# A change to a kernel

A Trainium2 kernel in Tile. Each change is traced through the code before it is run; then its result is given, and at the end why.

## The inputs

From the reference program:

~~~python
D_MODEL = 2048
BATCH = 1
SEQ = 256
DEPTH = 2
HEAD_DIM = 64
RWKV_HEADS = 16
NSA_HEADS = 16
D_RWKV = RWKV_HEADS * HEAD_DIM
D_NSA = NSA_HEADS * HEAD_DIM
D_MIX = D_RWKV + D_NSA
DECAY_LORA = 96
AAA_LORA = 96
MV_LORA = 64
GATE_LORA = 256
GN_EPS = 64e-5
NSA_KV_HEADS = 4
NSA_KV = NSA_KV_HEADS * HEAD_DIM
CMP_BLOCK = 32
CMP_STRIDE = 16
CMP_HIDDEN = 256
SEL_BLOCK = 64
N_SELECT = 8
WINDOW = 512
Q_BLOCK = 128
ROPE_THETA = 10000.0
NEG = -1e30
FORCE = 1e4
D_FF = 4 * D_MODEL
LN_EPS = 1e-5
DN_ALPHA = (2 * DEPTH) ** 0.25
DN_BETA = (8 * DEPTH) ** -0.25
RWKV_COLS = 3 * D_RWKV + DECAY_LORA + AAA_LORA + GATE_LORA
NSA_COLS = D_NSA + 6 * NSA_KV + 3 * NSA_HEADS
IN_COLS = RWKV_COLS + NSA_COLS
kernel_name = "hymba_rwkv7_nsa_deepnorm_adaln"
_drawn_inputs = setup_inputs
def setup_inputs(seed: int = 0) -> dict:
    key = jax.random.key(seed)
    keys = iter(jax.random.split(key, 40))
    nrm = lambda shape, s: jax.random.normal(next(keys), shape, jnp.float32) * s
    unif = lambda shape, lo, hi: jax.random.uniform(next(keys), shape, jnp.float32, lo, hi)
    L, D = DEPTH, D_MODEL
    return {
        "x": nrm((BATCH, SEQ, D), 1.0),
        "c": nrm((BATCH, D), 1.0),
        "w_ada": nrm((L, D, 6 * D), 0.2 * D ** -0.5),
        "b_ada": nrm((L, 6 * D), 0.02),
        "w_in": nrm((L, D, IN_COLS), D ** -0.5),
        "rwkv_mu": unif((L, RWKV_COLS), 0.0, 1.0),
        "rwkv_w0": unif((L, D_RWKV), -6.5, -1.5),
        "rwkv_w2": nrm((L, DECAY_LORA, D_RWKV), 0.5 * DECAY_LORA ** -0.5),
        "rwkv_a0": nrm((L, D_RWKV), 0.1),
        "rwkv_a2": nrm((L, AAA_LORA, D_RWKV), 0.5 * AAA_LORA ** -0.5),
        "rwkv_g2": nrm((L, GATE_LORA, D_RWKV), GATE_LORA ** -0.5),
        "rwkv_k_k": 0.85 + nrm((L, D_RWKV), 0.05),
        "rwkv_k_a": 1.0 + nrm((L, D_RWKV), 0.05),
        "rwkv_r_k": nrm((L, RWKV_HEADS, HEAD_DIM), 0.1),
        "rwkv_lnx_g": 1.0 + nrm((L, D_RWKV), 0.05),
        "rwkv_lnx_b": nrm((L, D_RWKV), 0.02),
        "rwkv_v0": nrm((L - 1, D_RWKV), 0.1),
        "rwkv_v1": nrm((L - 1, D_RWKV, MV_LORA), D_RWKV ** -0.5),
        "rwkv_v2": nrm((L - 1, MV_LORA, D_RWKV), 0.5 * MV_LORA ** -0.5),
        "nsa_cmp_pos": nrm((L, 2, CMP_BLOCK, HEAD_DIM), 0.1),
        "nsa_cmp_w1": nrm((L, 2, CMP_BLOCK * HEAD_DIM, CMP_HIDDEN), (CMP_BLOCK * HEAD_DIM) ** -0.5),
        "nsa_cmp_w2": nrm((L, 2, CMP_HIDDEN, HEAD_DIM), CMP_HIDDEN ** -0.5),
        "w_out": nrm((L, D_MIX, D), DN_BETA * D_MIX ** -0.5),
        "ln1_g": 1.0 + nrm((L, D), 0.05),
        "ln1_b": nrm((L, D), 0.02),
        "mlp_w1": nrm((L, D, D_FF), D ** -0.5),
        "mlp_w2": nrm((L, D_FF, D), DN_BETA * D_FF ** -0.5),
        "ln2_g": 1.0 + nrm((L, D), 0.05),
        "ln2_b": nrm((L, D), 0.02),
    }
def setup_inputs(seed=0):
    import zlib
    import numpy as np
    out = dict(_drawn_inputs(seed))
    spreads = {}
    factors = {'rwkv_w2': 8.0,
     'rwkv_a0': 6.341,
     'rwkv_k_k': 6.233,
     'rwkv_k_a': 5.112,
     'rwkv_lnx_g': 5.844,
     'rwkv_lnx_b': 8.0,
     'rwkv_v0': 8.0,
     'nsa_cmp_pos': 5.565}
    for name, (base, spread) in spreads.items():
        noise = np.random.default_rng([zlib.crc32(name.encode()), seed]).standard_normal(out[name].shape)
        drawn = base * np.exp(spread * noise) if base else spread * noise
        out[name] = __import__('jax').numpy.asarray(drawn.astype(out[name].dtype))
    for name, factor in factors.items():
        out[name] = (out[name] * factor).astype(out[name].dtype)
    return out
~~~

## The kernel

This version passes the check below. Parts that the changes do not touch are left out, as marked.

~~~python
import math
from contextlib import ExitStack
import numpy as np
import concourse.bacc as bacc
import concourse.bass as bass
import concourse.tile as tile
from concourse import mybir
from concourse.bass_utils import run_bass_kernel_spmd
FT = mybir.dt.float32
FR = mybir.dt.float32r
I32 = mybir.dt.int32
AF = mybir.ActivationFunctionType
OP = mybir.AluOpType
PSUM = bass.MemoryType.PSUM
D, T, NL, FF = 2048, 256, 2, 8192
ALPHA = float((2 * NL) ** 0.25)
LN_EPS, GN_EPS = 1e-5, 64e-5
NEG = -1e30
NC_CMP = 15
LAM = -0.5 * math.exp(-0.5)
PAIRS = [(4 * (2 * (j // 4)) + j % 4, 4 * (2 * (j // 4) + 1) + j % 4) for j in range(8)]
VOFF, _o = {}, 0
# ... lines 23 to 26 left out
NV = _o
# ... lines 28 to 33 left out
NCST = _o
def constants():
    f = np.float32
    c = np.zeros((128, NCST), f)
    def put(n, v):
        o, w = COFF[n]
        c[:, o:o + w] = v
# ... lines 41 to 46 left out
    rot = np.zeros((128, 128), f)
# ... lines 48 to 54 left out
    put("cos", np.tile(np.cos(ang).T, (4, 1)))
    put("sin", np.tile(np.sin(ang).T, (4, 1)))
# ... lines 57 to 65 left out
    hi = (p[:, None] // 64 == np.arange(2)[None]).astype(f)
# ... lines 67 to 70 left out
def lay_out(a):
# ... lines 72 to 81 left out
    RW, NB = 3520, 3520 + 1024
# ... lines 83 to 87 left out
    rk = lambda p: list(range(p * 128, p * 128 + 128)) + list(range(1024 + p * 128, 1024 + p * 128 + 128))
# ... lines 89 to 99 left out
    def normal(w):
        l, k, n = w.shape
        return w.reshape(l, k // 1024, 8, 128, n // 128, 128).transpose(0, 4, 1, 3, 2, 5).reshape(l, -1, 128, 1024)
    def kout(w, g):
        l, k, n = w.shape
        return w.reshape(l, k // (128 * g), g, 128, n).transpose(0, 1, 3, 2, 4).reshape(l, -1, 128, g * n)
    win = [kout(w[..., :1024], 1), np.concatenate([kout(w[:1, :, 1024:1536], 2), normal(w[1:, :, 1024:1536])], 0),
           normal(w[..., 1536:3584]), kout(w[..., 3584:4096], 2), normal(w[..., 4096:])]
# ... lines 108 to 114 left out
    out["w2"] = np.concatenate([normal(w[:, g * 2048:(g + 1) * 2048]) for g in range(4)], 1)
    ch = lambda v: v.reshape(NL, -1, 128).transpose(0, 2, 1)
    vec = np.zeros((NL, 128, NV), f)
    def put(n, v, l=slice(None)):
        o, wd = VOFF[n]
        vec[l, :, o:o + wd] = v
# ... lines 121 to 123 left out
    put("mu", ch(mu))
    for n, s in (("w0", "w0"), ("a0", "a0"), ("kk", "k_k"), ("ka", "k_a"), ("rk", "r_k"), ("lg", "lnx_g"), ("lb", "lnx_b")):
        put(n, ch(a["rwkv_" + s].reshape(NL, -1)))
    put("v0", a["rwkv_v0"].reshape(8, 128).T, 1)
# ... lines 128 to 133 left out
    out["g2"] = np.ascontiguousarray(a["rwkv_g2"].reshape(NL, 2, 128, 8, 128).transpose(0, 3, 2, 1, 4)).reshape(NL, 8, 128, 256)
    out["v1"] = np.ascontiguousarray(a["rwkv_v1"].reshape(8, 128, 64).transpose(1, 0, 2)).reshape(128, 512)
    out["v2"] = np.ascontiguousarray(a["rwkv_v2"].reshape(64, 1024))
    out["cw1"] = np.ascontiguousarray(a["nsa_cmp_w1"].reshape(NL, 2, 4, 4, 128, 256).transpose(0, 1, 2, 4, 3, 5)).reshape(NL, 2, 4, 128, 1024)
    out["cw2"] = np.ascontiguousarray(a["nsa_cmp_w2"].reshape(NL, 2, 2, 128, 64).transpose(0, 3, 1, 2, 4)).reshape(NL, 128, 256)
    pos = a["nsa_cmp_pos"].reshape(NL, 2, 16, 2, 64).transpose(0, 4, 1, 3, 2).reshape(NL, 64, 64)
    out["pos"] = np.concatenate([pos, pos], 1)
    return {k: np.ascontiguousarray(v, dtype=f) for k, v in out.items()}
def tile_trunk(tc, ap, outT, dbg=None):
    nc = tc.nc
    V, A, G, PE, SY = nc.vector, nc.scalar, nc.gpsimd, nc.tensor, nc.sync
    with ExitStack() as ctx:
        sb = ctx.enter_context(tc.tile_pool(name="sb", bufs=1))
        psp = ctx.enter_context(tc.tile_pool(name="psp", bufs=1, space=PSUM))
        drp = ctx.enter_context(tc.tile_pool(name="drp", bufs=1, space=bass.MemoryType.DRAM))
        BUFS = {"S": 56, "wf": 3, "wh": 2, "wl": 2, "UR": 8, "TM": 8, "BK": 8, "SV": 2, "QB": 2, "ZV": 2, "Us": 2, "rk": 4, "sh": 2,
                "loa": 2, "loc": 1, "sm": 2, "PT": 2, "tya": 6, "tyc": 6, "tyn": 8, "acc": 2, "mxa": 2, "mxc": 2, "mxn": 2}
        def st(tag, shape, dt=FT, name=None):
            if dbg is not None:
                dbg.setdefault("_sz", {})
                dbg["_sz"][tag] = max(dbg["_sz"].get(tag, 0), int(np.prod(shape[1:])) * 4 * BUFS.get(tag, 1))
            return sb.tile(shape, dt, name=name or tag, tag=tag, bufs=BUFS.get(tag, 1))
        def slab(dt=FT, name="slab"):
            return st("S", [128, T], dt, name)
        def mx(th, shape, name="mx"):
            return psp.tile(shape, FT, name=name, tag="mx" + th, bufs=2)
        def accb(shape, name="acc", tag="acc"):
            return psp.tile(shape, FT, name=name, tag=tag, bufs=2)
        def tiny(th, n, dt=FT):
            return st("ty" + th, [128, n], dt)
        cst = st("cst", [128, NCST])
        SY.dma_start(cst, ap["cst"])
        cs = lambda n: cst[:, COFF[n][0]:COFF[n][0] + COFF[n][1]]
        ident = cs("ident")
        Dt = st("Dt", [128, 32, 32])
        G.memset(Dt, 0.0)
        ax_d = drp.tile([128, 16, T], FT, name="ax_d")
        v_d = [drp.tile([128, 8, T], FT, name=f"v_d{l}") for l in range(NL)]
        def mm(o, l, r, start=True, stop=True):
            PE.matmul(o, l, r, start=start, stop=stop, skip_group_check=True)
        def dump(name, t):
            if dbg and name in dbg:
                SY.dma_start(dbg[name], t)
        def split(hi_src, lo_src=None):
            hi, lo = slab(FR, "hi"), slab(FR, "lo")
            A.copy(hi, hi_src)
            V.tensor_sub(lo, lo_src if lo_src is not None else hi_src, hi.bitcast(FT))
            return hi, lo
        def unit(src):
            wf = st("wf", [128, 1024])
            SY.dma_start(wf, src)
            wh, wl = st("wh", [128, 1024], FR), st("wl", [128, 1024], FR)
            with tc.high_priority(1000000):
                A.copy(wh, wf)
                V.tensor_sub(wl, wf, wh.bitcast(FT))
            return wh, wl
        def mm3(o, w, x, first, last):
            (wh, wl), (xh, xl) = w, x
            mm(o, wh, xh, first, False)
            mm(o, wl, xh, False, False)
            mm(o, wh, xl, False, last)
        def block(src, u0, xs, evict):
            acc = accb([128, T])
            for u in range(2):
                wh, wl = unit(src[u0 + u])
                for k in range(8):
                    s = slice(k * 128, k * 128 + 128)
                    mm3(acc, (wh[:, s], wl[:, s]), xs[u * 8 + k], u + k == 0, u * 8 + k == 15)
            with tc.high_priority(500000):
                evict(acc)
        def kouter(src, u0, xs, evict, wide=False):
            accs = [accb([128, 2, T], tag=t) for t in ("acc", "acc", "mxc", "mxc", "mxa", "mxa")[:6 if wide else 4]]
            for kt in range(16):
                if wide and kt % 2 == 0:
                    wide(kt // 2)
                wh, wl = unit(src[u0 + kt])
                for b in range(8):
                    s = slice(b * 128, b * 128 + 128)
                    mm3(accs[b // 2][:, b % 2], (wh[:, s], wl[:, s]), xs(kt), kt == 0 and b % 2 == 0, kt == 15)
                if wide and kt % 2 == 1:
                    wh, wl = unit(src[u0 + 16 + kt // 2])
                    for k in (kt - 1, kt):
                        for b in range(4):
                            s = slice(k % 2 * 512 + b * 128, k % 2 * 512 + b * 128 + 128)
                            mm3(accs[4 + b // 2][:, b % 2], (wh[:, s], wl[:, s]), xs(k), k == 0 and b % 2 == 0, k == 15)
            with tc.high_priority(500000):
                for b in range(12 if wide else 8):
                    evict(b, accs[b // 2][:, b % 2])
        def rsqrt(y, v, t):
            V.tensor_scalar(y.bitcast(I32), v.bitcast(I32), -0.5, 1597463007.0, op0=OP.mult, op1=OP.add)
            for _ in range(3):
                V.tensor_mul(t, y, y)
                V.scalar_tensor_tensor(t, t, -0.5, v, op0=OP.mult, op1=OP.mult)
                V.scalar_tensor_tensor(y, t, 1.5, y, op0=OP.add, op1=OP.mult)
        def head_rsqrt(th, sq, ind, floor, eps):
            rows = mx(th, [2, T], "rows")
            mm(rows, ind, sq)
            rs = st("ex" + th, [2, T], name="rows")
            A.copy(rs, rows)
            tp = mx(th, [128, 2, 2], "tp")
            for i in range(2):
                PE.transpose(tp[:, i], rs[:, i * 128:i * 128 + 128], ident[0:2, 0:2])
            v, y, t = tiny(th, 4), tiny(th, 4), tiny(th, 4)
            if floor is not None:
                V.tensor_scalar(v, tp.rearrange("p a b -> p (a b)"), floor, None, op0=OP.max)
            else:
                V.tensor_scalar(v, tp.rearrange("p a b -> p (a b)"), eps, None, op0=OP.add)
            rsqrt(y, v, t)
# ... lines 242 to 253 left out
        def vc(l, n, i=None, w=1):
            o, wd = VOFF[n]
            return vecs[l][:, o:o + wd] if i is None else vecs[l][:, o + i:o + i + w]
        def cond_half(h):
            cb, th = st("SV", [128, 1024], name="cond"), st("QB", [128, 1024], name="condt")
            src = ap["c"]
            SY.dma_start(cb, bass.AP(tensor=src.tensor, offset=src.offset + h * 1024, ap=[[0, 128], [1, 1024]]))
            A.activation(th, cb, AF.Tanh, scale=0.5)
            V.scalar_tensor_tensor(cb, th, 1.0, cb, op0=OP.add, op1=OP.mult)
            return cb
        def ada(l, b, h, cb):
            wa = st("QB", [128, 1024], name="wa")
            SY.dma_start(wa, ap["wada"][l, b, :, h * 1024:h * 1024 + 1024])
            mod, half = mods[l]
            init = vc(l, "bada", b) if h == 0 else half[:, b:b + 1]
            dst = (half if h == 0 else mod)[:, b:b + 1]
            V.tensor_tensor_reduce(wa, wa, cb, 0.5, init, OP.mult, OP.add, dst)
        MODG = {n: i * 16 for i, n in enumerate(("sh_m", "sc_m", "gt_m", "sh_f", "sc_f", "gt_f"))}
        def md(l, n, i=0, w=16):
            return mods[l][0][:, MODG[n] + i:MODG[n] + i + w]
        cT, cTt = st("cT", [128, 16]), tiny("n", 16)
        SY.dma_start(cT, ap["cT"])
        A.activation(cTt, cT, AF.Tanh, scale=0.5)
        V.scalar_tensor_tensor(cT, cTt, 1.0, cT, op0=OP.add, op1=OP.mult)
        V.tensor_scalar(cT, cT, 0.5, None, op0=OP.mult)
        one_sc = st("osc0", [128, 16])
        hs = []
        def ada_pe(src, u0, dst, tags):
            gv = psp.tile([128, 512], FT, name="gv", tag=tags[0], bufs=2)
            n = 1024 // tags[2]
            for u in range(8 * n):
                w = st(tags[1], [128, 2 // n, 512], name="wap")
                SY.dma_start(w, src[u0 + u // n].rearrange("p (a b) -> p a b", a=2)[:, u % n * (2 // n):(u % n + 1) * (2 // n)])
                for k in range(2 // n):
                    kt = u * 2 // n + k
                    r = slice(kt % 4 * 32, kt % 4 * 32 + 32)
                    mm(gv[r], cT[:, kt:kt + 1].to_broadcast([128, 32]), w[:, k], kt < 4, kt >= 12)
            gs = st("hsb", [128, 512], name="gs")
            A.copy(gs, gv)
            gt = mx("n", [128, 4, 128], "gt")
            for i in range(4):
                PE.transpose(gt[:, i], gs[:, i * 128:i * 128 + 128], ident)
            V.tensor_reduce(dst, gt[:, :, 0:128:32], axis=mybir.AxisListType.X, op=OP.add)
        def first(g):
            m4 = tiny("n", 4)
            ada_pe(ap["wad0"], 8 * g, m4, ("mxn", "UR", 512))
            ks = slice(2 * g, 2 * g + 2)
            V.tensor_add(md(0, "sh_m")[:, ks], m4[:, 0:2], vc(0, "bada", MODG["sh_m"] + 2 * g, 2))
            V.tensor_add(md(0, "sc_m")[:, ks], m4[:, 2:4], vc(0, "bada", MODG["sc_m"] + 2 * g, 2))
            V.tensor_scalar(one_sc[:, ks], md(0, "sc_m")[:, ks], 1.0, None, op0=OP.add)
            for kt in (2 * g, 2 * g + 1):
                x = st("BK", [128, T], name="xin")
                SY.dma_start(x, ap["xT"][:, kt])
                hi, lo, h = slab(FR, "hhi"), slab(FR, "hlo"), st("sh", [128, T + 1], name="h")
                A.activation(hi, x, AF.Identity, bias=md(0, "sh_m", kt, 1), scale=one_sc[:, kt:kt + 1])
                V.tensor_scalar(h[:, :T], x, one_sc[:, kt:kt + 1], md(0, "sh_m", kt, 1), op0=OP.mult, op1=OP.add)
                V.tensor_sub(lo, h[:, :T], hi.bitcast(FT))
                hs.append((hi, lo))
        for l in range(NL):
            dv = st(f"dv", [128, 28 + 8 * 5], name="dv")
            omu, hw0, ha0, hka, omka, hv0 = dv[:, 0:28], dv[:, 28:36], dv[:, 36:44], dv[:, 44:52], dv[:, 52:60], dv[:, 60:68]
            V.tensor_scalar(omu, vc(l, "mu"), -1.0, 1.0, op0=OP.mult, op1=OP.add)
            for dst, n in ((hw0, "w0"), (ha0, "a0"), (hka, "ka"), (hv0, "v0")):
                V.tensor_scalar(dst, vc(l, n), 0.5, None, op0=OP.mult)
            V.tensor_scalar(omka, vc(l, "ka"), -0.5, 1.0, op0=OP.mult, op1=OP.add)
            win = ap["win"][l]
            def shifted(acc, b, dst):
                t = st("sh", [128, T + 1], name="sht")
                G.memset(t[:, 0:1], 0.0)
                A.mul(t[:, 1:T + 1], acc, vc(l, "mu", b))
                V.scalar_tensor_tensor(dst, acc, omu[:, b:b + 1], t[:, 0:T], op0=OP.mult, op1=OP.add)
            lora, vT, rkt = {}, [None] * 8, {}
            def ev0(b, acc):
                t = st(f"lx{b}", [128, T]) if b < 4 else slab(name="vT") if b < 12 else st("rk", [128, T])
                shifted(acc, b, t)
                if b < 4:
                    lora[b] = t
                elif b < 12:
                    vT[b - 4] = t
                else:
                    rkt[b - 12] = t
# ... lines 335 to 409 left out
                V.scalar_tensor_tensor(sq, r, vc(l, "rk", pi), kp, op0=OP.mult, op1=OP.mult)
# ... lines 411 to 443 left out
            def rwkv_b(H):
# ... lines 445 to 455 left out
                yield
                O1 = st("QB", [128, 32, 32], name="O1")
                V.transpose(O1.rearrange("p u t -> p t u"), Tt)
                for h in range(2):
                    for q in range(2):
                        r0 = h * 64 + q * 32
                        for p in range(4):
                            (A.copy if q == 0 else V.tensor_copy)(H["TM"][p][h][r0:r0 + 32, :, q * 32:q * 32 + 32],
                                                                 O1[r0:r0 + 32, p * 4:p * 4 + 4])
                O2 = st("QB", [128, 32, 32], name="O2")
                V.transpose(O2.rearrange("p u c -> p c u"), Tt.rearrange("p i c -> p c i"))
                for h in range(2):
                    q0, q1 = h * 64, h * 64 + 32
                    hp = mx("c", [128, 4, 4, 32], "hp")
                    for p in range(4):
                        for c in range(4):
                            mm(hp[q1:q1 + 32, p, c], H["TM"][p][h][q0:q0 + 32, c, 32:64], O2[q0:q0 + 32, p * 4 + c])
                    hsb = st("hsb", [128, 4, 4, 32], name="hsb")
                    A.copy(hsb[q1:q1 + 32], hp[q1:q1 + 32])
                    xp = mx("c", [128, 4, 4, 32], "xp")
                    for p in range(4):
                        for c in range(4):
                            mm(xp[q0:q0 + 32, p, c], hsb[q1:q1 + 32, p, c], H["TM"][p][h][q1:q1 + 32, c, 32:64])
                    for p in range(4):
                        A.mul(H["TM"][p][h][q0:q0 + 32, :, 32:64], xp[q0:q0 + 32, p], -1.0)
            def rwkv_c(H):
                SV = H["SV"]
                og = H["og"] = [slab(name="og") for _ in range(4)]
                Sc = st("Sc", [128, 4, 64])
                G.memset(Sc, 0.0)
                for h in range(2):
                    G.memset(SV[h][h * 64:h * 64 + 64, :, 0], 0.0)
                for c in range(4):
                    up = mx("c", [128, 4, 64], "up")
                    for p in range(4):
                        for h in range(2):
                            mm(up[h * 64:h * 64 + 64, p], H["UR"][p][h][:, c, 0:64], SV[h][:, p, c])
                    us = st("Us", [128, 4, 64])
                    A.copy(us, up)
                    zp = mx("c", [128, 4, 64], "zp")
                    for p in range(4):
                        for h in range(2):
                            mm(zp[h * 64:h * 64 + 64, p], H["TM"][p][h][:, c, 0:64], us[:, p])
                    ZV = [st(f"ZV", [128, 4, 64]) for _ in range(2)]
                    for h in range(2):
                        me, ot = slice(h * 64, h * 64 + 64), slice(64 - h * 64, 128 - h * 64)
                        G.tensor_copy(ZV[h][ot], SV[h][ot, :, c])
                        if h == 0:
                            A.mul(ZV[h][me], zp[me], -1.0)
                        else:
                            V.tensor_scalar(ZV[h][me], zp[me], -1.0, None, op0=OP.mult)
                    if c < 3:
                        sp = mx("c", [128, 4, 64], "sp")
                        for p in range(4):
                            for h in range(2):
                                mm(sp[h * 64:h * 64 + 64, p], H["BK"][p][h][:, c], ZV[h][:, p])
                        t = st("Us", [128, 4, 64], name="snew")
                        V.tensor_add(t, sp, Sc)
                        pc = H["PC"][:, :, c:c + 1].to_broadcast([128, 4, 64])
                        for h in range(2):
                            me = slice(h * 64, h * 64 + 64)
                            V.tensor_mul(SV[h][me, :, c + 1], t[me], pc[me])
                        G.tensor_mul(Sc, t, pc)
                    op = mx("c", [128, 4, 64], "op")
                    for p in range(4):
                        for h in range(2):
                            o = op[h * 64:h * 64 + 64, p]
                            mm(o, SV[h][:, p, c], H["UR"][p][h][:, c, 64:128], True, False)
                            mm(o, ZV[h][:, p], H["TM"][p][h][:, c, 64:128], False, True)
                    for p in range(4):
                        A.copy(og[p][:, c * 64:c * 64 + 64], op[:, p])
                    yield
            def rwkv_out(H, p, pi):
# ... lines 529 to 539 left out
                gp = mx("c", [128, T], "gp2")
                mm(gp, g2[:, 0:128], lora[2], True, False)
                mm(gp, g2[:, 128:256], lora[3], False, True)
                mix[pi] = H["bv"][p]
                V.tensor_mul(mix[pi], cen, gp)
            def half_in(half):
                H = {"UR": [[None] * 2 for _ in range(4)], "TM": [[None] * 2 for _ in range(4)], "BK": [[None] * 2 for _ in range(4)],
                     "bv": [None] * 4, "SV": [st("SV", [128, 4, 4, 64], name="SV") for _ in range(2)],
                     "PC": st("PC", [128, 4, 4])}
                for p in range(4):
                    pi = half * 4 + p
                    for i in range(2):
                        b = 12 + 2 * pi + i
                        block(win, 2 * b if half == 0 else 2 * (b + 12), hs, lambda acc: ev0(b, acc))
                        side()
                    rwkv_a(pi, p, rkt.pop(2 * pi), rkt.pop(2 * pi + 1), H)
                return H
            def half_out(half, H):
                yield from rwkv_b(H)
                yield
                yield from rwkv_c(H)
                for p in range(4):
                    rwkv_out(H, p, half * 4 + p)
                    yield
            queue = []
            def side(n=1):
                for _ in range(n):
                    while queue:
                        try:
                            next(queue[0])
                            break
                        except StopIteration:
                            queue.pop(0)
            queue.append(half_out(0, half_in(0)))
            def rope(acc, dst):
                x = st("n1", [128, T], name="rx")
                A.copy(x, acc)
                rp = mx("n", [128, T], "rp")
                mm(rp, cs("rot"), x)
                V.tensor_mul(x, x, cs("cos"))
                s = st("n2", [128, T], name="rsn")
                V.tensor_mul(s, rp, cs("sin"))
                V.tensor_add(dst, x, s)
            def mid_ada(g):
                m4 = tiny("n", 4)
                ada_pe(ap["wad1"], 8 * g, m4, ("acc", "wf", 1024))
                o = 32 + 4 * g
                V.tensor_add(mods[0][0][:, o:o + 4], m4, vc(0, "bada", o, 4))
            u = 40
            cin = [[None] * 2 for _ in range(2)]
            for kv in range(2):
                for gp in range(2):
                    t = slab(name="cin")
                    cin[kv][gp] = t
                    block(win, u, hs, (lambda acc, t=t: rope(acc, t)) if kv == 0 else (lambda acc, t=t: A.copy(t, acc)))
                    u += 2
                    side()
            pos = st("pos", [128, 2, 2, 16])
            SY.dma_start(pos, ap["pos"][l].rearrange("p (a b c) -> p a b c", a=2, b=2))
            cw2 = st("cw2", [128, 2, 2, 64])
            SY.dma_start(cw2, ap["cw2"][l].rearrange("p (a b c) -> p a b c", a=2, b=2))
            kcd = st("kcd", [128, 2, 16])
            vcb = st("vcb", [64, 2, 128])
            G.memset(vcb, 0.0)
            def compress(kv):
                kcp = st("QN", [128, 16, 4, NC_CMP], name="kcp")
                for g in range(4):
                    rows = slice((g % 2) * 64, (g % 2) * 64 + 64)
                    for jj in range(2):
                        src = cin[kv][g // 2]
                        s = bass.AP(tensor=src.tensor, offset=src[rows, jj:jj + 1].offset, ap=[[src.ap[0][0], 64], [2, 16], [16, NC_CMP]])
                        V.tensor_add(kcp[jj * 64:jj * 64 + 64, :, g], s, pos[rows, kv, jj, :, None].to_broadcast([64, 16, NC_CMP]))
                hid = mx("n", [128, 2, 64], "hid")
                for q in range(4):
                    w = st("wf", [128, 4, 256], name="cw1")
                    SY.dma_start(w, ap["cw1"][l, kv, q].rearrange("p (a b) -> p a b", a=4))
                    for j in range(4):
                        for b in range(2):
                            mm(hid[:, b, 0:60], w[:, j, b * 128:b * 128 + 128], kcp[:, 4 * q + j].rearrange("p g c -> p (g c)"),
                               q + j + b == 0, q * 4 + j == 15)
                x, y = st("cg1", [128, 2, 60]), st("cg2", [128, 2, 60])
                A.copy(x, hid[:, :, 0:60])
                A.activation(y, x, AF.Square)
                V.tensor_scalar(y, y, 0.044715, 1.0, op0=OP.mult, op1=OP.add)
                V.tensor_mul(y, y, x)
                A.activation(y, y, AF.Tanh, scale=math.sqrt(2.0 / math.pi))
                V.scalar_tensor_tensor(x, y, 1.0, x, op0=OP.add, op1=OP.mult)
                if kv == 0:
                    kp = mx("n", [128, 2, 16], "kp")
                    for g in range(4):
                        o = kp[(g % 2) * 64:(g % 2) * 64 + 64, g // 2, 0:NC_CMP]
                        for b in range(2):
                            mm(o, cw2[:, 0, b], x[:, b, g * NC_CMP:(g + 1) * NC_CMP], b == 0, b == 1)
                    A.mul(kcd[:, :, 0:NC_CMP], kp[:, :, 0:NC_CMP], 0.5)
                else:
                    vp = mx("n", [64, 2, 64], "vp2")
                    for g in range(4):
                        o = vp[(g % 2) * 32:(g % 2) * 32 + NC_CMP, g // 2]
                        for b in range(2):
                            mm(o, x[:, b, g * NC_CMP:(g + 1) * NC_CMP], cw2[:, 1, b], b == 0, b == 1)
                    for h in range(2):
                        A.mul(vcb[h * 32:h * 32 + NC_CMP, :, h * 64:h * 64 + 64], vp[h * 32:h * 32 + NC_CMP], 0.5)
            Kd = [[None] * 2 for _ in range(2)]
            for br in range(2):
                for gp in range(2):
                    t = slab(name="Kd")
                    Kd[br][gp] = t
                    block(win, u, hs, lambda acc, t=t: rope(acc, t))
                    u += 2
                    side()
                compress(br)
            va = [accb([128, 512], "va") for _ in range(2)]
            for q in range(8):
                wh, wl = unit(win[u + q])
                for k in range(2):
                    xh, xl = hs[2 * q + k]
                    s = slice(k * 512, k * 512 + 512)
                    for i in range(2):
                        c = slice(i * 128, i * 128 + 128)
                        mm(va[i], xh[:, c], wh[:, s], q + k == 0, False)
                        mm(va[i], xl[:, c], wh[:, s], False, False)
                        mm(va[i], xh[:, c], wl[:, s], False, q + k == 8)
                if q % 2 == 1:
                    side()
            u += 8
            Vt = []
            for i in range(2):
                Vt.append([slab(name="Vt") for _ in range(2)])
                for a in range(2):
                    A.copy(Vt[i][a], va[i][:, a * T:a * T + T])
            def attend(j, q):
                gp = j // 4
                pc = st("pc", [128, 2, 2, 32])
                G.memset(pc, 0.0)
                for h in range(2):
                    rows = slice(h * 64, h * 64 + 64)
                    s = mx("n", [128, 2, 16], "cs")
                    for i in range(2):
                        mm(s[:, i, 0:NC_CMP], q[rows, i * 128:i * 128 + 128], kcd[rows, gp, 0:NC_CMP])
                    V.tensor_add(pc[:, :, h, 0:NC_CMP], s[:, :, 0:NC_CMP], cs("cadd").rearrange("p (a b) -> p a b", a=2)[:, :, 0:NC_CMP])
                pv = pc[:, :, :, 0:NC_CMP]
                m, sm = tiny("n", 4), tiny("n", 4)
                m4 = m.rearrange("p (a b) -> p a b", a=2)
                V.tensor_reduce(m4, pv, axis=mybir.AxisListType.X, op=OP.max)
                V.tensor_sub(pv, pv, m4[:, :, :, None].to_broadcast([128, 2, 2, NC_CMP]))
                A.activation(pv, pv, AF.Exp, scale=0.125)
                s4 = sm.rearrange("p (a b) -> p a b", a=2)
# ... lines 687 to 698 left out
                o = mx("a", [128, T], "ot")
                mm(o, vcb[:, gp], cts, True, False)
                for br in range(2):
                    for h in range(2):
                        rows = slice(h * 64, h * 64 + 64)
                        s = mx("n", [128, 384], "sc")
                        mm(s[:, 0:128], q[rows, 0:128], Kd[br][gp][rows, 0:128])
                        mm(s[:, 128:384], q[rows, 128:256], Kd[br][gp][rows])
                        P = st("sm", [128, 384], name="P")
                        m, z = tiny("n", 2), tiny("n", 2)
                        am = cs("amask")
                        V.tensor_tensor_reduce(P[:, 0:128], s[:, 0:128], am[:, 128:256], 1.0, -3e38, OP.add, OP.max, m[:, 0:1])
                        V.tensor_tensor_reduce(P[:, 128:384], s[:, 128:384], am, 1.0, -3e38, OP.add, OP.max, m[:, 1:2])
# ... lines 712 to 714 left out
                        V.reciprocal(z, z)
                        V.tensor_mul(z, z, gj[:, :, h, 1 + br])
                        V.tensor_scalar(P[:, 0:128], P[:, 0:128], z[:, 0:1], None, op0=OP.mult)
                        V.tensor_scalar(P[:, 128:384], P[:, 128:384], z[:, 1:2], None, op0=OP.mult)
                        pt = mx("n", [128, 384], "pt")
                        for i in range(3):
                            PE.transpose(pt[:, i * 128:i * 128 + 128], P[:, i * 128:i * 128 + 128], ident)
                        pts = st("PT", [128, 384], name="pts")
                        (A.copy if h == 0 else V.tensor_copy)(pts, pt)
                        g = gp * 2 + h
                        mm(o[rows, 0:T], Vt[0][br][:, g * 64:g * 64 + 64], pts[:, 0:256], False, False)
                        mm(o[rows, 128:T], Vt[1][br][:, g * 64:g * 64 + 64], pts[:, 256:384], False, True)
                mix[8 + j] = slab(name="mix")
                A.copy(mix[8 + j], o)
            assert u == 64
            H = half_in(1)
            side(20)
            queue.append(half_out(1, H))
            u = 80
            for j in range(8):
                q = st("q", [128, T])
                block(win, u, hs, lambda acc: rope(acc, q))
                u += 2
                if l == 0:
                    mid_ada(j)
                attend(j, q)
                side(2)
            side(20)
            if l == 0:
                for j in range(8, 12):
                    mid_ada(j)
            for j in range(16):
                mix[j] = split(mix[j])
            assert u == 96
            if dbg:
                for j in range(16):
                    if f"mixh{l}" in dbg:
                        SY.dma_start(dbg[f"mixh{l}"][:, j], mix[j][0].bitcast(FT))
                        SY.dma_start(dbg[f"mixl{l}"][:, j], mix[j][1].bitcast(FT))
            def norm_start():
                return {"t": [], "s0": None, "sd": None, "sq": None}
            def add_sq(N, d):
                x = st("a7", [128, T], name="d2")
                if N["sq"] is None:
                    N["sq"] = st("a3", [128, T], name="sq")
                    A.activation(N["sq"], d, AF.Square)
                else:
                    A.activation(x, d, AF.Square)
                    V.tensor_add(N["sq"], N["sq"], x)
# ... lines 764 to 787 left out
            def norm_end(N, emit):
# ... lines 789 to 804 left out
                AB = mx("n", [128, 2, 2, 128], "AB")
# ... lines 806 to 809 left out
                for m in range(16):
# ... lines 811 to 813 left out
                    emit(m, d)
            def affine(n, g, b, sc, sh):
                dvv = st("aff", [128, 4, 16], name=n)
                o = tiny("n", 16)
                V.tensor_scalar(o, sc, 1.0, None, op0=OP.add)
                V.tensor_mul(dvv[:, 0], g, o)
                V.tensor_mul(dvv[:, 1], b, o)
                V.tensor_add(dvv[:, 1], dvv[:, 1], sh)
                V.tensor_scalar(dvv[:, 2], g, ALPHA, None, op0=OP.mult)
                V.tensor_scalar(dvv[:, 3], b, ALPHA, None, op0=OP.mult)
                return dvv
            def modulated(m, xn, dv4, hs):
                hi, lo, h = slab(FR, "hhi"), slab(FR, "hlo"), st("sh", [128, T + 1], name="h")
                A.activation(hi, xn, AF.Identity, bias=dv4[:, 1, m:m + 1], scale=dv4[:, 0, m:m + 1])
                V.tensor_scalar(h[:, :T], xn, dv4[:, 0, m:m + 1], dv4[:, 1, m:m + 1], op0=OP.mult, op1=OP.add)
                V.tensor_sub(lo, h[:, :T], hi.bitcast(FT))
                hs.append((hi, lo))
            og1 = st("og1", [128, 16])
            V.tensor_scalar(og1, md(l, "gt_m"), 1.0, None, op0=OP.add)
            N = norm_start()
            res = [st("UR", [128, 2, T], name="res") for _ in range(8)]
            def ev_out(m, acc):
                x = st("BK", [128, T], name="axr")
                if l == 0:
                    SY.dma_start(x, ap["xT"][:, m])
                    A.mul(x, x, ALPHA)
                else:
                    SY.dma_start(x, ax_d[:, m])
                t = res[m // 2][:, m % 2]
                V.scalar_tensor_tensor(t, acc, og1[:, m:m + 1], x, op0=OP.mult, op1=OP.add)
                norm_add(N, t)
            wout = ap["wout"][l]
            kouter(wout, 0, lambda kt: mix[kt], ev_out)
            for m in range(8, 16):
                block(wout, 2 * m, mix, lambda acc: ev_out(m, acc))
            dv4 = affine("aff1", vc(l, "l1g"), vc(l, "l1b"), md(l, "sc_f"), md(l, "sh_f"))
            hs = []
            def emit1(m, xn):
                modulated(m, xn, dv4, hs)
                A.activation(xn, xn, AF.Identity, bias=dv4[:, 3, m:m + 1], scale=dv4[:, 2, m:m + 1])
            norm_end(N, emit1)
            if dbg and f"h{l}" in dbg:
                for m in range(16):
                    SY.dma_start(dbg[f"h{l}"][:, m], hs[m][0].bitcast(FT))
            ada_todo = []
            if l == 0:
                cc = [cond_half(0), cond_half(1)]
                ada_todo = [(0, b) for b in range(80, 96)] + [(1, b) for b in range(96)]
            def some_ada(n):
                for _ in range(n):
                    if ada_todo:
                        al, b = ada_todo.pop(0)
                        for h in range(2):
                            ada(al, b, h, cc[h])
            y = [st("TM", [128, 2, T], name="y") for _ in range(8)]
            og2 = st("og2", [128, 16])
            N = norm_start()
            w1, w2 = ap["w1"][l], ap["w2"][l]
            for g in range(4):
                hid = [None] * 16
                def ev_hid(b, acc):
                    t = st("sh", [128, T + 1], name="relu2")
                    A.activation(t[:, :T], acc, AF.Relu)
                    hi, lo = (st("S" if b >= 4 else "BK", [128, T], FR, n) for n in ("hi", "lo"))
                    A.activation(hi, t[:, :T], AF.Square)
                    V.tensor_mul(t[:, :T], t[:, :T], t[:, :T])
                    V.tensor_sub(lo, t[:, :T], hi.bitcast(FT))
                    hid[b] = (hi, lo)
                for b in range(16):
                    if g == 0 and b < 8:
                        if b == 0:
                            kouter(w1, 0, lambda kt: hs[kt], ev_hid)
                        continue
                    block(w1, 2 * (g * 16 + b), hs, lambda acc: ev_hid(b, acc))
                    some_ada(1)
                for m in range(16):
                    yt = y[m // 2][:, m % 2]
                    def ev_y(acc):
                        if g == 0:
                            A.copy(yt, acc)
                        elif g < 3:
                            V.tensor_add(yt, yt, acc)
                        else:
                            V.tensor_add(yt, yt, acc)
                            if m == 0:
                                V.tensor_scalar(og2, md(l, "gt_f"), 1.0, None, op0=OP.add)
                            t = res[m // 2][:, m % 2]
                            V.scalar_tensor_tensor(t, yt, og2[:, m:m + 1], t, op0=OP.mult, op1=OP.add)
                            norm_add(N, t)
                    block(w2, g * 32 + 2 * m, hid, ev_y)
                    some_ada(1)
            if l == 0:
                some_ada(200)
                del cc
                dv4 = affine("aff2", vc(l, "l2g"), vc(l, "l2b"), md(1, "sc_m"), md(1, "sh_m"))
                hs = []
                def emit2(m, xn):
                    modulated(m, xn, dv4, hs)
                    A.activation(xn, xn, AF.Identity, bias=dv4[:, 3, m:m + 1], scale=dv4[:, 2, m:m + 1])
                    SY.dma_start(ax_d[:, m], xn)
                norm_end(N, emit2)
            else:
                def emit3(m, xn):
                    V.tensor_scalar(xn, xn, vc(l, "l2g", m), vc(l, "l2b", m), op0=OP.mult, op1=OP.add)
                    SY.dma_start(outT[:, m], xn)
                norm_end(N, emit3)
def kernel(**inputs):
    arrays = lay_out(inputs)
    nc = bacc.Bacc("TRN2", target_bir_lowering=False, num_devices=1)
    aps = {n: nc.dram_tensor("in_" + n, a.shape, FT, kind="ExternalInput").ap() for n, a in arrays.items()}
    outT = nc.dram_tensor("outT", (128, 16, T), FT, kind="ExternalOutput").ap()
    with tile.TileContext(nc) as tc:
        tile_trunk(tc, aps, outT)
    r = run_bass_kernel_spmd(nc, [{"in_" + n: a for n, a in arrays.items()}], core_ids=[0])
    o = np.asarray(r.results[0]["outT"])
    return np.ascontiguousarray(o.transpose(1, 0, 2).reshape(D, T).T)[None]
~~~

## The check

Each version is built for the chip and then run in the instruction-level simulator with its race detector on. The run must end, and the outputs must be finite and agree with the reference within bounds. A version can fail by a data race, a semaphore race, a deadlock, NaN or inf, wrong values, a read of memory that it has not written, or a refusal by the build. The simulator fills memory that was never written with NaN and refuses most reads of bytes that still belong to an earlier tile. Tile gives a tile its slot at its first write; tiles of one tag take their slots in the order in which the code first writes them, while other ready work may be reordered; a deadlock over slots is found when the kernel is built.

## Change 1, to the kernel above

~~~diff
--- before.py
+++ after.py
@@ -146,7 +146,7 @@
         sb = ctx.enter_context(tc.tile_pool(name="sb", bufs=1))
         psp = ctx.enter_context(tc.tile_pool(name="psp", bufs=1, space=PSUM))
         drp = ctx.enter_context(tc.tile_pool(name="drp", bufs=1, space=bass.MemoryType.DRAM))
-        BUFS = {"S": 56, "wf": 3, "wh": 2, "wl": 2, "UR": 8, "TM": 8, "BK": 8, "SV": 2, "QB": 2, "ZV": 2, "Us": 2, "rk": 4, "sh": 2,
+        BUFS = {"S": 53, "OG": 4, "wf": 3, "wh": 2, "wl": 2, "UR": 8, "TM": 8, "BK": 8, "SV": 2, "QB": 2, "ZV": 2, "Us": 2, "rk": 4, "sh": 2,
                 "loa": 2, "loc": 1, "sm": 2, "PT": 2, "tya": 6, "tyc": 6, "tyn": 8, "acc": 2, "mxa": 2, "mxc": 2, "mxn": 2}
         def st(tag, shape, dt=FT, name=None):
             if dbg is not None:
@@ -192,15 +192,16 @@
             mm(o, wh, xh, first, False)
             mm(o, wl, xh, False, False)
             mm(o, wh, xl, False, last)
-        def block(src, u0, xs, evict):
-            acc = accb([128, T])
+        def block(src, u0, xs, evict, rot=False):
+            bank = accb([128, 2, T])
+            acc = bank[:, 0]
             for u in range(2):
                 wh, wl = unit(src[u0 + u])
                 for k in range(8):
                     s = slice(k * 128, k * 128 + 128)
                     mm3(acc, (wh[:, s], wl[:, s]), xs[u * 8 + k], u + k == 0, u * 8 + k == 15)
             with tc.high_priority(500000):
-                evict(acc)
+                evict(acc, bank[:, 1]) if rot else evict(acc)
         def kouter(src, u0, xs, evict, wide=False):
             accs = [accb([128, 2, T], tag=t) for t in ("acc", "acc", "mxc", "mxc", "mxa", "mxa")[:6 if wide else 4]]
             for kt in range(16):
@@ -288,9 +289,9 @@
                     kt = u * 2 // n + k
                     r = slice(kt % 4 * 32, kt % 4 * 32 + 32)
                     mm(gv[r], cT[:, kt:kt + 1].to_broadcast([128, 32]), w[:, k], kt < 4, kt >= 12)
-            gs = st("hsb", [128, 512], name="gs")
+            gs = st("QN", [128, 512], name="gs")
             A.copy(gs, gv)
-            gt = mx("n", [128, 4, 128], "gt")
+            gt = psp.tile([128, 4, 128], FT, name="gt", tag=tags[0], bufs=2)
             for i in range(4):
                 PE.transpose(gt[:, i], gs[:, i * 128:i * 128 + 128], ident)
             V.tensor_reduce(dst, gt[:, :, 0:128:32], axis=mybir.AxisListType.X, op=OP.add)
@@ -480,7 +481,7 @@
                         A.mul(H["TM"][p][h][q0:q0 + 32, :, 32:64], xp[q0:q0 + 32, p], -1.0)
             def rwkv_c(H):
                 SV = H["SV"]
-                og = H["og"] = [slab(name="og") for _ in range(4)]
+                og = H["og"] = [st("OG", [128, T], name="og") for _ in range(4)]
                 Sc = st("Sc", [128, 4, 64])
                 G.memset(Sc, 0.0)
                 for h in range(2):
@@ -571,17 +572,16 @@
                         except StopIteration:
                             queue.pop(0)
             queue.append(half_out(0, half_in(0)))
-            def rope(acc, dst):
+            def rope(acc, rp, dst):
                 x = st("n1", [128, T], name="rx")
                 A.copy(x, acc)
-                rp = mx("n", [128, T], "rp")
-                mm(rp, cs("rot"), x)
+                mm(rp, cs("rot"), x, False, True)
                 V.tensor_mul(x, x, cs("cos"))
                 s = st("n2", [128, T], name="rsn")
                 V.tensor_mul(s, rp, cs("sin"))
                 V.tensor_add(dst, x, s)
             def mid_ada(g):
-                m4 = tiny("n", 4)
+                m4 = st("m4", [128, 4])
                 ada_pe(ap["wad1"], 8 * g, m4, ("acc", "wf", 1024))
                 o = 32 + 4 * g
                 V.tensor_add(mods[0][0][:, o:o + 4], m4, vc(0, "bada", o, 4))
@@ -591,7 +591,7 @@
                 for gp in range(2):
                     t = slab(name="cin")
                     cin[kv][gp] = t
-                    block(win, u, hs, (lambda acc, t=t: rope(acc, t)) if kv == 0 else (lambda acc, t=t: A.copy(t, acc)))
+                    block(win, u, hs, lambda acc, rp, t=t: rope(acc, rp, t) if kv == 0 else A.copy(t, acc), True)
                     u += 2
                     side()
             pos = st("pos", [128, 2, 2, 16])
@@ -601,7 +601,7 @@
             kcd = st("kcd", [128, 2, 16])
             vcb = st("vcb", [64, 2, 128])
             G.memset(vcb, 0.0)
-            def compress(kv):
+            def compress_in(kv):
                 kcp = st("QN", [128, 16, 4, NC_CMP], name="kcp")
                 for g in range(4):
                     rows = slice((g % 2) * 64, (g % 2) * 64 + 64)
@@ -609,6 +609,8 @@
                         src = cin[kv][g // 2]
                         s = bass.AP(tensor=src.tensor, offset=src[rows, jj:jj + 1].offset, ap=[[src.ap[0][0], 64], [2, 16], [16, NC_CMP]])
                         V.tensor_add(kcp[jj * 64:jj * 64 + 64, :, g], s, pos[rows, kv, jj, :, None].to_broadcast([64, 16, NC_CMP]))
+                return kcp
+            def compress(kv, kcp):
                 hid = mx("n", [128, 2, 64], "hid")
                 for q in range(4):
                     w = st("wf", [128, 4, 256], name="cw1")
@@ -640,14 +642,17 @@
                     for h in range(2):
                         A.mul(vcb[h * 32:h * 32 + NC_CMP, :, h * 64:h * 64 + 64], vp[h * 32:h * 32 + NC_CMP], 0.5)
             Kd = [[None] * 2 for _ in range(2)]
+            kcp = compress_in(0)
             for br in range(2):
                 for gp in range(2):
                     t = slab(name="Kd")
                     Kd[br][gp] = t
-                    block(win, u, hs, lambda acc, t=t: rope(acc, t))
+                    block(win, u, hs, lambda acc, rp, t=t: rope(acc, rp, t), True)
                     u += 2
                     side()
-                compress(br)
+                compress(br, kcp)
+                if br == 0:
+                    kcp = compress_in(1)
             va = [accb([128, 512], "va") for _ in range(2)]
             for q in range(8):
                 wh, wl = unit(win[u + q])
@@ -732,8 +737,8 @@
             queue.append(half_out(1, H))
             u = 80
             for j in range(8):
-                q = st("q", [128, T])
-                block(win, u, hs, lambda acc: rope(acc, q))
+                q = st("rk", [128, T], name="q")
+                block(win, u, hs, lambda acc, rp: rope(acc, rp, q), True)
                 u += 2
                 if l == 0:
                     mid_ada(j)
@@ -874,7 +879,7 @@
                 def ev_hid(b, acc):
                     t = st("sh", [128, T + 1], name="relu2")
                     A.activation(t[:, :T], acc, AF.Relu)
-                    hi, lo = (st("S" if b >= 4 else "BK", [128, T], FR, n) for n in ("hi", "lo"))
+                    hi, lo = (st("BK" if b < 4 else "OG" if b < 6 else "rk" if b < 8 else "S", [128, T], FR, n) for n in ("hi", "lo"))
                     A.activation(hi, t[:, :T], AF.Square)
                     V.tensor_mul(t[:, :T], t[:, :T], t[:, :T])
                     V.tensor_sub(lo, t[:, :T], hi.bitcast(FT))
~~~

### Trace

1. The hunks, in order.
 - `BUFS`: tag S goes from 56 to 53 slots, and a new tag OG gets 4.
 - `block`: the accumulator becomes half 0 of a `[128, 2, T]` PSUM tile (tag acc). With `rot=True`, half 1 is handed to `evict`.
 - `ada_pe`: `gs` moves from tag hsb to QN. `gt` moves from mxn to `tags[0]`, which is mxn in `first` and acc in `mid_ada`.
 - `rwkv_c`: `og` moves from S to OG.
 - `rope`: `rp` is the passed half bank, written with start False. `m4` in `mid_ada` gets its own tag m4.
 - `cin`, `Kd` and `q` blocks pass two-argument evictions.
 - `compress` splits into `compress_in` (writes `kcp`, tag QN) and `compress`.
 - `q` moves from tag q to rk.
 - `ev_hid`: BK for b<4, OG for 4 and 5, rk for 6 and 7, S for 8 to 15.

2. Bank shape. `accb([128, 2, T])` is 2·256·4 = 2048 bytes, one PSUM bank. `kouter` already draws the same shape under tag acc, and PSUM tiles are padded to a bank, so acc still takes two banks. `evict(acc, bank[:, 1]) if rot else evict(acc)`: `ev0`, `ev_out`, `ev_hid` and `ev_y` call without `rot` and take one argument; `cin`, `Kd` and `q` pass `rot` and take two. The `kv` test in the cin lambda runs inside `block`, before the loop variable moves.

3. Does `mm(rp, cs("rot"), x, False, True)` add onto stale data? The first matmul of the block has start True (`u + k == 0`) and M = 128. The Trainium skill's PSUM page says such a matmul clears the written bits of the whole 2 KiB bank over all quadrants written, hence also columns 256 to 511. The other 47 matmuls write columns 0 to 255 only and set only those columns' bits. No matmul with start True enters the bank until rp. So rp's bits are clear and it overwrites. `hid[:, 1]` in `compress` starts its fp32 group the same way.

4. Could the rp matmul disturb acc, or collide with a reader? `A.copy(x, acc)` produces `x`, and the rp matmul reads `x`, so ScalarE has left the bank before TensorE writes it. VectorE reads rp in `V.tensor_mul(s, rp, cs("sin"))` after the matmul, by the data dependency. Meanwhile `V.tensor_mul(x, x, cs("cos"))` must wait for the matmul's read of `x`; both are tracked on tile `x`. Only one input of the sin multiply is in PSUM, which is legal. The slot is reused only after this read.

5. acc order in a q trip with `mid_ada`: bank(j), gv, gt, bank(j+1), on two slots. bank(j) in slot 0 is freed by the rope's sin multiply; gv is in slot 1; gt takes slot 0 after that. gt's transposes need `gs`, which needs gv complete. gv frees after `A.copy(gs, gv)`, and bank(j+1) takes slot 1. Every arrow points backward. The last calls (j = 8..11) have just gv and gt alternating. In `first`, gv and gt take the two mxn slots, while `kouter` wide holds acc, mxc and mxa: no overlap. `gt` is 4·128·4 = 2048 bytes, still one bank, and its reduction view is unchanged.

6. QN has one slot of at least 16·4·15·4 = 3840 bytes; `gs` needs 2048. Can `kcp` held across blocks block something it depends on? `compress_in(0)` writes it before the Kd blocks of br 0, and `compress(0, kcp)` reads it with 32 matmuls after them. `compress_in(1)` then waits for those matmuls only, and `compress(1, kcp)` ends its use. Between them come `block` (wf, wh, wl, acc) and `side()` (rwkv_c, rwkv_out). The printed rwkv lines use QB, hsb, Us, ZV and OG, not QN. Lines 445 to 455 and 529 to 539 are left out and are not guessed at. Even so, the Kd blocks and compress matmuls have no printed input from the rwkv generators.

7. Who writes `kcp`'s inputs? `pos` is loaded just above and `cin[0]` is filled by the first two cin blocks, both before `compress_in(0)`. `cin[1]` is filled by the next two, before `compress_in(1)`. Each `kcp` half is written by jj = 0 and 1, for all four g: fully written before the matmuls. The name is rebound only after `compress(0, kcp)` has been traced.

8. Is rk free for `q`? Each half draws 8 rk tiles on 4 slots, so by the third pair the first pair must already have been released within `half_in`, else the earlier version would stop there. After `half_in(1)`, q0..q7 cycle through 4 slots, each released by `attend(j)`'s matmuls. A q for j = 4 waits for attend(0), which is earlier.

9. OG: half 0's four `og` are read by `rwkv_out`, emitted by `side(20)` at the latest, before `queue.append(half_out(1, H))`. Half 1's four follow and are drained by the `side(2)` calls within the q loop. Then `ev_hid` b = 4, 5 takes four tiles; b = 6, 7 takes rk's four; b<4 takes BK's eight: counts match exactly. For g = 1, these wait for g = 0's w2 blocks, all earlier in the code; the eviction holds only an acc slot which those earlier blocks no longer need.

10. S at 53. In the MLP: hs 32 + hid 8..15 of 16 = 48. The q loop is the tight place: hs 32, Kd 4, Vt 4, mix 8+j, plus the `bv` tiles. Their tag is left out; take them as slabs at the worst, 8. At j = 3: 32+8+4+4+4 = 52. `Kd[br][0]` serves only gp 0, so two slabs go after attend(3). At j = 6: 32+8+2+4+7 = 53, exactly full. For j = 7, mix[15] is written after the last q block, whose matmuls release hs and need no S slot. `split` then draws from the freed 32. The `og` four no longer count here. Temporaries of rwkv_a come in `half_in(1)`, when the count is 32+8+4+4 = 48. No cycle shows.

11. Space: S −3 KiB, OG +4, tag q −1, so zero. `m4` adds one padded 32 bytes. hsb stays at 2 KiB for `rwkv_b`. The total cannot be formed because vector and constant widths are left out.

12. `m4` in `mid_ada`: one slot, written by the reduction and read by the following add, both on VectorE; next call's write waits for that read through Tile. Mixed FT and FR tiles under OG and rk are sized alike, as S and BK already mix them.

13. Weighing. The riskiest new access is rp without first_mm in the accumulator's bank; `u + k == 0` being the only start True there closes it. The slot cut closes with 53 at its tightest under the pessimistic reading, with a residual risk in the unseen S and QN users. No fault follows from the printed lines, so the forecast is that the version passes.

Verdict before the run: it passes the check (chance of passing: 80 in 100).

### Result

The version passed the check.

## Why change 1 passed

A near version deadlocked:

~~~text
DeadlockException: Deadlock detected!
Tile v2_19056 (needed by I-19058, InstDMACopy from kernel.py::363) is waiting for a slot of tag 'loa' of pool 'sb' (bufs=2); all of that tag's slots are held by v2_19032, v2_19044.
Tile Sc_23086 (needed by I-23087, InstMemset from kernel.py::486) is waiting for a slot of tag 'Sc' (without tag= or offset=, a tile's tag is its name) of pool 'sb' (bufs=1); all of that tag's slots are held by Sc_20504.
Tile g2_21202 (needed by I-21203, InstDMACopy from kernel.py::531) is waiting for a slot of tag 'loc' of pool 'sb' (bufs=1); all of that tag's slots are held by g2_21092.
[cut]
~~~

From that version to this one:

~~~diff
--- before.py
+++ after.py
@@ -880,5 +880,5 @@
                     t = st("sh", [128, T + 1], name="relu2")
                     A.activation(t[:, :T], acc, AF.Relu)
-                    hi, lo = (st("S" if b >= 4 else "BK", [128, T], FR, n) for n in ("hi", "lo"))
+                    hi, lo = (st("BK" if b < 4 else "OG" if b < 6 else "rk" if b < 8 else "S", [128, T], FR, n) for n in ("hi", "lo"))
                     A.activation(hi, t[:, :T], AF.Square)
                     V.tensor_mul(t[:, :T], t[:, :T], t[:, :T])
~~~

The place most likely to break is tag S, cut to 53 slots, in the MLP. `hs` holds 16 pairs, 32 slabs, until the last w1 block. Every w2 block reads all 16 `hid` pairs, so none is freed before `hid[15]` is written. The passing line sends b<4 to BK (8 tiles), b=4,5 to OG (4), b=6,7 to rk (4) and only b=8..15 to S: 32+16 = 48 of 53. BK, OG and rk have 8, 4 and 4 slots.

The near version differs in that line alone. Its `"S" if b >= 4 else "BK"` needs 32+24 = 56. Slot 53 goes to `hi` of b=14, and its `lo` waits for a slab that only later blocks could free. The kernel before the change ran the same line with S at 56, an exact fit.

The printed part of the message names loa, Sc and loc, not S. Likely these are later loads and a memset, placed early and then held behind the stall; the S waiter would be in the cut part. The deciding rule, that a tile needs a free slot of its tag at its first write, comes from the stated Tile behaviour and the counts from the code.

On a chip. No chip run of this version is shown, and a pass in the simulator leaves that open.

The trace in hindsight. Steps 9 and 10 decided it: the 8, 4 and 4 tiles fit BK, OG and rk, and S holds 48 in the MLP. They did not work out the 56 that the old line needs.

Step 6's "waits for those matmuls only" is too narrow: `compress_in(1)` also reads `cin[1]` and `pos`, as step 7 says. Step 9's "the eviction holds only an acc slot" is false: `ev_hid` first writes `t` (tag sh) from `acc`, so while `hi` waits it holds a sh slot and acc is already read. The w2 blocks of g = 0 use no sh, so the conclusion stands.

Step 10's q-loop peak of 53 guesses that `bv` is in S. Steps 6, 8 and 9 lean on left-out lines for the users of QN and the release of rk and `og`. The pass settles in the checker that no slot cycle arises there, and that the build found space; it does not show the true S peak.

To carry over. When a change cuts a tag's slots, recount every phase that draws from it, the distant ones too: here 32 `hs` slabs plus the `hid` slabs that all stay live until the last one is written.
